# A change to a kernel

A Trainium2 kernel in raw Bass. Each change is traced through the code before it is run; then its result is given, and at the end why.

## The inputs

From the reference program:

~~~python
D_MODEL = 1024
BATCH = 1
SEQ = 256
DEPTH = 2
N_MIXERS = 2
N_CONV_LAYERS = (DEPTH + 1) // 2
N_MLA_LAYERS = DEPTH // 2
N_DENSE_LAYERS = (DEPTH + 1) // 2
N_MOE_LAYERS = DEPTH // 2
CONV_WIDTH = 3
N_HEADS = 8
QK_NOPE_DIM = 128
QK_ROPE_DIM = 64
QK_HEAD_DIM = QK_NOPE_DIM + QK_ROPE_DIM
V_HEAD_DIM = 128
Q_LORA_RANK = 384
KV_LORA_RANK = 256
ROPE_THETA = 10000.0
Q_BLOCK = 128
D_FF_DENSE = 2816
N_EXPERTS = 8
TOP_K = 2
D_FF_EXPERT = 2048
EPS = 1e-6
DEPTH_2 = 1
CHUNK = 64
MEM_LEN = 256
FOX_HEADS = 8
FOX_HEAD_DIM = 64
FOX_WIDTH = FOX_HEADS * FOX_HEAD_DIM
POOL_WIDTH = D_MODEL - FOX_WIDTH
POOL_WINDOWS = (2, 4, 8, 16)
POOL_GROUPS = len(POOL_WINDOWS)
POOL_GROUP_DIM = POOL_WIDTH // POOL_GROUPS
IN_COLS = 3 * FOX_WIDTH + POOL_WIDTH + FOX_HEADS
MEM_HEADS = 4
MEM_HEAD_DIM = 128
MEM_WIDTH = MEM_HEADS * MEM_HEAD_DIM
D_FF = ((-(-8 * D_MODEL // 3) + 255) // 256) * 256
_drawn_inputs = setup_inputs
def setup_inputs(seed=0):
    out = dict(first_inputs(seed))
    for name, value in second_inputs(seed + 1).items():
        if name != "x":
            out[name + "_2"] = value
    return out
def setup_inputs(seed=0):
    import zlib
    import numpy as np
    out = dict(_drawn_inputs(seed))
    spreads = {}
    factors = {'mla_q_a_norm': 8.0,
     'mla_kv_a_norm': 6.504,
     'mla_q_norm': 8.0,
     'mla_k_norm': 7.701,
     'g_q_fox_2': 6.218,
     'g_k_fox_2': 8.0,
     'g_mem_q_2': 8.0,
     'g_mem_kv_2': 8.0,
     'g_q_mem_2': 8.0,
     'g_k_mem_2': 8.0,
     'g_ffn_2': 8.0}
    for name, (base, spread) in spreads.items():
        noise = np.random.default_rng([zlib.crc32(name.encode()), seed]).standard_normal(out[name].shape)
        drawn = base * np.exp(spread * noise) if base else spread * noise
        out[name] = __import__('jax').numpy.asarray(drawn.astype(out[name].dtype))
    for name, factor in factors.items():
        out[name] = (out[name] * factor).astype(out[name].dtype)
    return out
~~~

## The kernel

This version passes the check below. Parts that the changes do not touch are left out, as marked.

~~~python
from contextlib import ExitStack
import concourse.bass as bass
import numpy as np
from concourse import mybir
P = 128
F32 = mybir.dt.float32
F32R = mybir.dt.float32r
I32 = mybir.dt.int32
ALU = mybir.AluOpType
ACT = mybir.ActivationFunctionType
AX = mybir.AxisListType
D = 1024
KD = D // P
T = 2
S = T * P
HALF = 512
# ... lines 17 to 20 left out
CHUNK = 2048
RING = 4
AHEAD = 3
HEADS, NOPE, ROPE = 8, 128, 64
QK = NOPE + ROPE
Q_RANK, KV_RANK = 384, 256
KQ, KKV = Q_RANK // P, KV_RANK // P
# ... lines 28 to 32 left out
FOX_HEADS, FOX_DIM = 8, 64
FOX = FOX_HEADS * FOX_DIM
WINDOWS = (2, 4, 8, 16)
MEM_HEADS, MEM_DIM = 4, 128
MEM = MEM_HEADS * MEM_DIM
NEG = -1e30
JOB_SCATTER, JOB_TURN, JOB_PUT, JOB_GATHER, JOB_GATE = (0, 1, 3, 4), (2, 5, 7, 11), 6, (8, 9), 10
JOBS, PROLOGUE_JOBS = 12, 4
# ... lines 41 to 46 stand in the diff
C_END = C_SEL + FOX_HEADS * P
def shape_constants():
    c = np.zeros((P, C_END), np.float32)
    row, col = np.arange(P)[:, None], np.arange(P)[None, :]
    c[:, C_IDENT:C_IDENT + P] = row == col
    for at in (0, 2 * P):
        c[:, C_MASK + at:C_MASK + at + P] = np.where(col <= row, 0.0, NEG)
# ... lines 54 to 57 left out
    c[:, C_FREQ:C_FREQ + ROPE // 2] = np.float32(10000.0) ** (
        -np.arange(0, ROPE, 2, dtype=np.float32) / np.float32(ROPE))
    c[:, C_TIE:C_TIE + E] = E - np.arange(E)
    for h in range(FOX_HEADS):
        c[h, C_SEL + h * P:C_SEL + (h + 1) * P] = -(FOX_DIM ** 0.5)
    bands = np.zeros((P, len(WINDOWS), T, S), np.float32)
    now = np.arange(S)[None, :]
    for g, w in enumerate(WINDOWS):
        for t in range(T):
# ... lines 67 to 72 stand in the diff
    ("q_nope", 1), ("k_nope", 1), ("g_mix_2", 8), ("g_q_fox", 1), ("g_k_fox", 1), ("pool_scale", 4),
    ("g_mem_q", 8), ("g_mem_kv", 8), ("g_q_mem", 1), ("g_k_mem", 1), ("g_ffn_2", 8)]
GAIN_AT = {name: sum(n for _, n in GAINS[:i]) for i, (name, _) in enumerate(GAINS)}
N_GAINS = sum(n for _, n in GAINS)
def weight_stream(A):
    def rows(w, k0, kn, c0, n):
        return w[k0 * P:(k0 + kn) * P, c0:c0 + n].rearrange("(k p) n -> p k n", p=P)
    def tall(name, w, k, c0, n):
        step = min(k, CHUNK // n)
# ... lines 82 to 90 left out
    for half in range(2):
# ... lines 92 to 116 left out
        g, part, half = c // 4, c // 2 % 2, c % 2
# ... lines 118 to 123 left out
def build(nc, A, out, upto=None):
# ... lines 125 to 132 left out
    with ExitStack() as ctx:
        sems = {}
        def sem(name):
            if name not in sems:
                sems[name] = ctx.enter_context(nc.semaphore(name))
            return sems[name]
        def sb(name, shape, dt=F32):
            return ctx.enter_context(nc.sbuf_tensor(name, shape, dt))
# ... lines 141 to 147 left out
        const = sb("const", [P, C_END])
        gain = sb("gain", [P, N_GAINS])
# ... lines 150 to 152 left out
        root = sb("root", [P, T])
        rinv = sb("rinv", [P, T])
        router = sb("router", [P, KD, E])
        router_hi = sb("router_hi", [P, KD, E], F32R)
        router_lo = sb("router_lo", [P, KD, E], F32R)
        forget_w = sb("forget_w", [P, KD, FOX_HEADS])
        forget_hi = sb("forget_hi", [P, KD, FOX_HEADS], F32R)
        forget_lo = sb("forget_lo", [P, KD, FOX_HEADS], F32R)
        forget_b = sb("forget_b", [P, FOX_HEADS])
# ... lines 162 to 169 stand in the diff
        overflow = sb("overflow", [1, 1], I32)
        ident = const[:, C_IDENT:C_IDENT + P]
        mask = const[:, C_MASK:C_MASK + 3 * P]
        earlier = const[:, C_BEFORE:C_BEFORE + P]
        upto_now = const[:, C_UPTO:C_UPTO + P]
        ones = const[:, C_ONES:C_ONES + P]
        iota = const[:, C_IOTA:C_IOTA + P]
        M = {}
        def region(**shapes):
            with ExitStack() as inner:
                for name, spec in shapes.items():
                    shape, dt = spec if isinstance(spec, tuple) else (spec, F32)
# ... lines 182 to 196 stand in the diff
        region(moe_g=[P, D], h=[P, T, D], logitsT=[E, S], rt=[P, 20, T, E], rc=[P, 8, T],
               slot_of=[P, T, 2 * E + 1], gate_of=[P, T, 2 * E + 1], most=[P, 2],
               pick=[P, T, P], put=[P, S], gslot=[P, 1],
               gT_hi=([P, KD, P], F32R), gT_lo=([P, KD, P], F32R), e_silu=[P, HALF], e_act=[P, HALF],
               eT_hi=([P, FE // P, P], F32R), eT_lo=([P, FE // P, P], F32R), y=[P, D])
        memory = dict(memT_hi=([P, KD, S], F32R), memT_lo=([P, KD, S], F32R), m_ss=[P, T], m_root=[P, T],
                      m_rinv=[P, T], mh_ss=[P, 2, T, MEM_HEADS], mh_root=[P, 2, T, MEM_HEADS],
# ... lines 204 to 213 stand in the diff
            return (v[:, :width], v[:, width:3 * width].rearrange("p (b n) -> p b n", b=2),
                    v[:, 3 * width:5 * width].rearrange("p (b n) -> p b n", b=2))
        M["mla_s"], M["mla_p"], M["mla_pT"] = scratch(M["tmp"], 3 * P)
        M["fox_s"], M["fox_p"], M["fox_pT"] = scratch(M["fox_tmp"], 3 * P)
        M["mem_s"], M["mem_p"], M["mem_pT"] = scratch(M["mem_tmp"], 4 * P)
        bank = [ctx.enter_context(nc.psum_tensor(f"bank{i}", [P, HALF], F32)) for i in range(8)]
# ... lines 220 to 234 left out
        def split_high(i, e, stream):
# ... lines 236 to 239 left out
            nc.scalar.activation(w_hi[:, slot, :n], raw[:, slot, :n], ACT.Copy).then_inc(stream.high, 1)
# ... lines 241 to 256 left out
        def before(part, signal):
            times, by = gives[signal]
            names = list(by)
            return times * sum(by[n] for n in names[:names.index(part)])
# ... lines 261 to 274 left out
        def g(name, k=0):
            return gain[:, GAIN_AT[name] + k:GAIN_AT[name] + k + 1]
# ... lines 277 to 279 left out
        def _(sp):
            sp.dma_start(ident, A["shape_const"][:, :P]).then_inc(sem("loaded_ident"), 16)
# ... lines 282 to 285 left out
            for i, (_, view, k, n) in enumerate(first[:min(ENDS1, MOE0)]):
                load(i, 0, W1, view, k, n)
                if i == 1:
                    sp.dma_start(const[:, P:], A["shape_const"][:, P:]).then_inc(sem("loaded_const"), 16)
# ... lines 290 to 312 left out
        def _(pool):
            def small(dst, src, name, scattered=False):
                pool.dma_start(dst, src, allow_slow_non_contiguous=scattered).then_inc(sem("loaded_" + name), 16)
# ... lines 316 to 345 left out
            small(router[:, :, :], A["moe_router"][0].rearrange("(k p) e -> p k e", p=P), "router")
            small(forget_w[:, :, :], A["w_in_2"][0][:, 3 * FOX + HALF:].rearrange("(k p) h -> p k h", p=P), "forget")
            small(forget_b[:, :], A["b_forget_2"][0:1, :].partition_broadcast(P), "forget")
            if "moe" in parts:
                pool.wait_ge(sem("x_updated"), before("mla", "x_updated") + 4)
# ... lines 351 to 360 stand in the diff
            A_ = nc.scalar.activation
            act.dma_start(M["gain_rows"][:KD, :], A["norm_mix"][0].rearrange("(k p) -> k p", p=P))\
# ... lines 363 to 384 left out
            def mean_square(p, src, ss, rt):
# ... lines 386 to 389 left out
                A_(rt[:, :], ss[:, :], ACT.Sqrt, bias=eps[:, :], scale=1.0 / D).then_inc(sem("root"), 1)
            def ffn(p, w):
# ... lines 392 to 395 left out
                def act_high(group):
                    nonlocal turned
                    for j in range(FF_GROUPS[group][1] // S):
                        act.wait_ge(sem("act_turned"), before(p, "act_turned") + turned + 1)
                        b = 4 + 2 * (group % 2) + j
                        A_(hi[:, 2 * turned:2 * turned + 2, :].rearrange("p k s -> p (k s)"), bank[b][:, :],
                           ACT.Copy).then_inc(sem("act_high"), 1)
# ... lines 403 to 418 left out
            def attention(p, n_heads, blocks, scale, turn, value_part, filler=None):
                st, s_, p_, pT = M[p + "_st"], M[p + "_s"], M[p + "_p"], M[p + "_pT"]
                width = blocks[-1][1]
                def exps(h):
# ... lines 423 to 425 left out
                    for t, (a, b) in enumerate(blocks):
                        ins = A_(p_[:, h % 2, a:b], s_[:, a:b], ACT.Exp, bias=st[:, h % 2, 1, t:t + 1],
                                 scale=scale, accum_out=st[:, h % 2, 2, t:t + 1])
                    ins.then_inc(sem("exps_done"), 1)
                def copy_turned(h):
                    act.wait_ge(sem("pT_turned"), before(p, "pT_turned") + h + 1)
                    if h >= 2:
                        act.wait_ge(sem("values_in_psum"), before(p, "values_in_psum") + h - 1)
                    A_(pT[:, h % 2, :], bank[7][:, :width], ACT.Copy).then_inc(sem("pT"), 1)
                def value_high(h):
                    act.wait_ge(sem("values_in_psum"), before(p, "values_in_psum") + h + 1)
                    dst, src = value_part(h, xT_hi)
                    A_(dst, src, ACT.Copy).then_inc(sem("value_high"), 1)
# ... lines 439 to 447 left out
            A_(gain[:, :KD], bank[0][:, :KD], ACT.Copy).then_inc(sem("gains_ready"), 1)
# ... lines 449 to 452 left out
            A_(gain[:, KD:], bank[7][:, KD:N_GAINS], ACT.Copy).then_inc(sem("gains_ready"), 1)
# ... lines 454 to 456 left out
            A_(sin[:, :, :], angle[:, 0, :, :], ACT.Sin).then_inc(sem("rope_tables"), 1)
            act.wait_ge(sem("rope_tables"), 1)
            A_(nsin[:, :, :], sin[:, :, :], ACT.Copy, scale=-1.0).then_inc(sem("rope_tables"), 1)
# ... lines 460 to 466 left out
            def conv_v_turned(half):
                for j in range(2):
                    act.wait_ge(sem("conv_v_turned"), 2 * half + j + 1)
                    k = 4 * half + 2 * j
                    A_(M["vT"][:, k:k + 2, 2:], bank[4 + j][:, :].rearrange("p (k s) -> p k s", k=2),
                       ACT.Copy).then_inc(sem("conv_vT"), 1)
# ... lines 473 to 490 left out
            if "mla" in parts:
                dn, q, kv, tmp = M["dn"], M["q"], M["kv"], M["tmp"]
                norm("mla", x, x_ready["mla"], GAIN_OF["mla"], xT_hi, sumsq, root)
                act.wait_ge(sem("rinv"), before("mla", "rinv") + 1)
# ... lines 495 to 501 left out
                for j in range(2):
                    used(w1, i + 2 * j + 1)
                    for t in range(T):
                        ins = A_(dn[:, t, j * n:(j + 1) * n], bank[2 * j + t][:, :n], ACT.Copy,
                                 scale=rinv[:, t:t + 1])
# ... lines 507 to 524 left out
                for pair in range(HEADS // 2):
                    w1.ahead(start_of["mla_ukv"] + pair // 2)
                    act.wait_ge(sem("mla_kv_done"), pair + 1)
# ... lines 528 to 532 left out
                act.wait_ge(sem("mla_k_squares"), HEADS // 2)
                act.wait_ge(sem("mla_k_bias"), 1)
                for t in range(T):
                    ins = A_(M["qk_root"][:, t, HEADS:], M["qk_ss"][:, t, HEADS:], ACT.Sqrt, bias=M["k_bias"][:, t:t + 1],
                             scale=1.0 / QK)
# ... lines 538 to 540 left out
                for pair in range(UQ_GROUPS):
                    act.wait_ge(W1.used, start_of["mla_uq"] + pair + 1)
                    for t in range(T):
                        ins = A_(q[:, t, pair * 2 * QK:(pair + 1) * 2 * QK], bank[2 * (pair % 2) + t][:, :2 * QK], ACT.Copy,
                                 scale=M["c_rinv"][:, t:t + 1])
                    ins.then_inc(sem("mla_q_done"), 1)
                    act.wait_ge(sem("mla_q_done"), pair + 1)
                    for h in (2 * pair, 2 * pair + 1):
                        for t in range(T):
                            at_ = HALF + ((h - in_junk) * T + t) * QK
# ... lines 551 to 557 left out
                def turn(h):
                    act.wait_ge(sem("mla_nope_turned"), h + 1)
                    if h >= 2:
                        act.wait_ge(sem("scores_in_psum"), before("mla", "scores_in_psum") + h - 1)
                    A_(M["qkT"][:, h % 2, :S], bank[4][:, :S], ACT.Copy, scale=g("q_nope"))
                    A_(M["qkT"][:, h % 2, S:], bank[4][:, S:], ACT.Copy, scale=g("k_nope")).then_inc(sem("mla_qkT"), 1)
# ... lines 564 to 568 left out
            if "moe" in parts:
                h_, rt, rc = M["h"], M["rt"], M["rc"]
                act.wait_ge(sem("loaded_router"), 16)
                A_(router_hi[:, :, :], router[:, :, :], ACT.Copy).then_inc(sem("router_high"), 1)
# ... lines 573 to 578 left out
                def job_high(job, e, dst):
                    act.wait_ge(sem("moe_job"), PROLOGUE_JOBS + job + 1 + JOBS * e)
                    A_(dst, bank[6 + job % 2][:, :], ACT.Copy).then_inc(sem("moe_job_high"), 1)
# ... lines 582 to 606 left out
                A_(M["y"][:, :], const[:, :D], ACT.Copy, scale=0.0).then_inc(sem("moe_y"), 1)
# ... lines 608 to 620 left out
            if "fox" in parts:
                act.wait_ge(W1.used, MOE0 + E * EXPERT_CHUNKS + over * (E * EXPERT_CHUNKS))
                w2.ahead(-AHEAD)
                z, cs = M["z"], M["cs"]
                norm("fox", x, x_ready["fox"], GAIN_OF["fox"], xT_hi, sumsq, root, lambda: w2.ahead(1 - AHEAD))
                act.wait_ge(sem("loaded_forget"), 32)
                A_(forget_hi[:, :, :], forget_w[:, :, :], ACT.Copy).then_inc(sem("forget_high"), 1)
                act.wait_ge(sem("rinv"), before("fox", "rinv") + 1)
                for j in range(2):
                    used(w2, 2 * j + 1)
                    for t in range(T):
                        ins = A_(z[:, t, j * HALF:(j + 1) * HALF], bank[2 * j + t][:, :], ACT.Copy,
                                 scale=rinv[:, t:t + 1])
# ... lines 634 to 637 left out
                for t in range(T):
                    A_(M["fox_tmp"][:, t * 2 * FOX:(t + 1) * 2 * FOX], z[:, t, :2 * FOX], ACT.Square)\
                        .then_inc(sem("fox_head_squares"), 1)
                act.wait_ge(sem("fox_sums"), T)
                A_(M["f_root"][:, :, :], M["f_ss"][:, :, :], ACT.Sqrt, bias=eps[:, :], scale=1.0 / FOX_DIM)\
                    .then_inc(sem("fox_qk_root"), 1)
                act.wait_ge(sem("forget_abs"), 1)
                A_(cs[:, 2, :, :], cs[:, 1, :, :], ACT.Exp).then_inc(sem("forget_exp"), 1)
                act.wait_ge(sem("forget_exp"), 1)
                A_(cs[:, 3, :, :], cs[:, 2, :, :], ACT.Ln, bias=ones[:, 0:1]).then_inc(sem("forget_ln"), 1)
# ... lines 648 to 660 stand in the diff
                        A_(xT_hi[:, KD // 2 + h - 1, :], bank[5][:, :S], ACT.Copy, scale=g("pool_scale", h - 1))\
                            .then_inc(sem("pool_high"), 1)
                    if h < len(WINDOWS):
# ... lines 664 to 666 left out
                        A_(M["mixed"][:, :], bank[4][:, :S], ACT.Copy).then_inc(sem("pool_mixed_copied"), 1)
# ... lines 668 to 683 left out
                def turned_pairs(dst, gname, signal, name):
                    for k in range(MEM_HEADS // 2):
                        act.wait_ge(sem(signal), k + 1)
                        A_(dst[:, 2 * k:2 * k + 2, :], bank[4 + k][:, :].rearrange("p (h s) -> p h s", h=2), ACT.Copy,
                           scale=g(gname)).then_inc(sem(name), 1)
                act.wait_ge(sem("mem_k_done"), 1)
                act.wait_ge(sem("value_low"), before("fox", "value_low") + FOX_HEADS)
# ... lines 691 to 714 left out
        def _(dve):
# ... lines 716 to 757 left out
            def ffn(p, w):
# ... lines 759 to 761 left out
                def act_low(group):
                    nonlocal turned
                    for j in range(FF_GROUPS[group][1] // S):
                        dve.wait_ge(sem("act_high"), before(p, "act_high") + turned + 1)
                        b = 4 + 2 * (group % 2) + j
                        pair = slice(2 * turned, 2 * turned + 2)
# ... lines 768 to 787 left out
            def attention(p, n_heads, blocks, scale, turn, add_bias, value_part, filler=None):
                st, s_, p_ = M[p + "_st"], M[p + "_s"], M[p + "_p"]
                def scores(h):
                    dve.wait_ge(sem("scores_in_psum"), before(p, "scores_in_psum") + h + 1)
# ... lines 792 to 806 left out
                def value_low(h):
                    dve.wait_ge(sem("value_high"), before(p, "value_high") + h + 1)
                    lo_, src = value_part(h, xT_lo)
                    hi_, _ = value_part(h, xT_hi)
                    V.tensor_tensor(lo_, src, hi_.bitcast(F32), ALU.subtract).then_inc(sem("value_low"), 1)
# ... lines 812 to 873 left out
                V.tensor_tensor(M["yT_lo"][:, part, :], M["conv_y"][:, :, :], M["yT_hi"][:, part, :].bitcast(F32),
                                ALU.subtract).then_inc(sem("conv_y_low"), 1)
# ... lines 876 to 884 left out
            if "mla" in parts:
                dn, q, kv, tmp, rp = M["dn"], M["q"], M["kv"], M["tmp"], M["rope"]
# ... lines 887 to 898 left out
                for b in range(3):
                    dve.wait_ge(sem("mla_c_high"), b + 1)
                    for at_, k in enumerate(LATENTS[b]):
                        gk = g("q_a", k) if k < KQ else g("kv_a", k - KQ)
                        ins = V.scalar_tensor_tensor(M["cT_lo"][:, k, :], bank[4 + b][:, at_ * S:(at_ + 1) * S],
                                                     gk, M["cT_hi"][:, k, :].bitcast(F32), ALU.mult, ALU.subtract)
                    ins.then_inc(sem("mla_c_low"), 1)
# ... lines 906 to 912 stand in the diff
                V.tensor_tensor(kr[:, :, :], kr[:, :, :], kt[:, :, :], ALU.add)
                dve.wait_ge(sem("mla_rope_squares"), 1)
# ... lines 915 to 928 left out
                def rotate_queries(pair):
                    dve.wait_ge(sem("mla_q_done"), pair + 1)
# ... lines 931 to 943 left out
                def scale_keys(t):
                    rk = M["qk_rinv"][:, t, HEADS:]
                    kh = kv[:, t, :].rearrange("p (h d) -> p h d", h=HEADS)
                    V.tensor_tensor(kh[:, :, :NOPE], kh[:, :, :NOPE], per_feature(rk, NOPE), ALU.mult)
                    ins = V.tensor_tensor(rp[:, t, HEADS:, :], kr[:, t, :].unsqueeze(1).broadcast_to([P, HEADS, ROPE]),
                                    per_feature(rk, ROPE), ALU.mult)
                    if t == T - 1:
                        ins.then_inc(sem("mla_heads_ready"), 1)
                inverse("mla_qk_root", "mla_qk_rinv", 1, M["qk_rinv"][:, :, HEADS:], M["qk_root"][:, :, HEADS:])
                for t in range(T):
                    rotate_queries(t)
                    scale_keys(t)
# ... lines 956 to 967 stand in the diff
                                                     mask[:, a:b], ALU.mult, ALU.add)
                    link(ins)
                def split_out(h):
                    w1.ahead(start_of["mla_out"] + h // 2 - AHEAD)
                attention("mla", HEADS, [(0, P), (P, 3 * P)], QK ** -0.5, turn, add_mask,
                          lambda h, o: (o[:, h, :], bank[VALUE_BANKS[h % 2]][:, :S]), split_out)
                residual("mla", w1, start_of["mla_out"] + 3, True)
# ... lines 975 to 1120 left out
            if "fox" in parts:
                z, cs = M["z"], M["cs"]
                w2.ahead(-AHEAD)
                norm("fox", lambda: w2.ahead(1 - AHEAD))
                dve.wait_ge(sem("forget_high"), 1)
                V.tensor_tensor(forget_lo[:, :, :], forget_w[:, :, :], forget_hi[:, :, :].bitcast(F32), ALU.subtract)\
                    .then_inc(sem("forget_low"), 1)
                w2.ahead(1)
# ... lines 1129 to 1135 stand in the diff
                    V.tensor_reduce(M["f_ss"][:, t, :],
                                    M["fox_tmp"][:, t * 2 * FOX:(t + 1) * 2 * FOX].rearrange("p (h d) -> p h d", h=2 * FOX_HEADS),
                                    AX.X, ALU.add).then_inc(sem("fox_sums"), 1)
                dve.wait_ge(sem("forget_logits"), 1)
                for t in range(T):
                    ins = V.scalar_tensor_tensor(cs[:, 0, t, :], bank[7][:, S + t * FOX_HEADS:S + (t + 1) * FOX_HEADS],
# ... lines 1142 to 1144 left out
                V.tensor_tensor(cs[:, 1, :, :], cs[:, 0, :, :], cs[:, 4, :, :], ALU.min).then_inc(sem("forget_abs"), 1)
# ... lines 1146 to 1153 left out
                def fox_group(j):
                    used(w2, 2 * j + 1)
                    for t in range(T):
                        ins = V.tensor_scalar(z[:, t, j * HALF:(j + 1) * HALF], bank[2 * (j % 2) + t][:, :],
# ... lines 1158 to 1160 left out
                dve.wait_ge(sem("forget_sum"), 1)
                summed = bank[7][:, :T * FOX_HEADS].rearrange("p (t h) -> p t h", t=T)
# ... lines 1163 to 1169 stand in the diff
                        dve.wait_ge(sem("pool_high"), h)
                        V.scalar_tensor_tensor(xT_lo[:, KD // 2 + h - 1, :], bank[5][:, :S], g("pool_scale", h - 1),
# ... lines 1172 to 1175 left out
                def add_forget(h, s_):
                    for t, (a, b) in enumerate(((0, P), (P, 3 * P))):
                        ins = V.scalar_tensor_tensor(s_[:, a:b], bank[6][:, a:b], cs[:, 4, t, h:h + 1], mask[:, a:b],
                                                     ALU.add, ALU.add)
# ... lines 1180 to 1186 stand in the diff
                mkv = M["mkv"]
                dve.wait_ge(W2.used, start_of["mem_kv"] + 4)
# ... lines 1189 to 1218 left out
        def _(pe):
            mm, turn_ = nc.tensor.matmul, nc.tensor.transpose
# ... lines 1221 to 1228 left out
            def tall(w, i, e, xh, xl, k0, kn, n, banks, start, stop, tokens=T, turned_for=None):
                wh, wl = weights(w, i, e)
                for k in range(kn):
                    if turned_for and k % 2 == 0:
                        pe.wait_ge(sem("xT_low"), before(turned_for, "xT_low") + (k0 + k) // 2 + 1)
                    for t in range(tokens):
                        tok = slice(t * P, (t + 1) * P)
# ... lines 1236 to 1239 left out
            def wide(w, i, e, xh, xl, k0, banks, start, stop, tokens=T, halves_signal=None):
                wh, wl = weights(w, i, e)
                for half in range(2):
                    for k in range(2):
                        for t in range(tokens):
                            tok = slice(t * P, (t + 1) * P)
# ... lines 1246 to 1264 left out
            def out_half(w, i, k0, half, start, stop):
                wh, wl = weights(w, i, 0)
                for k in range(2):
                    for t in range(T):
                        tok = slice(t * P, (t + 1) * P)
# ... lines 1270 to 1273 left out
            def out_beside(p, w):
                def beside(h):
                    if h % 2 == 1 and h >= 3:
                        c = (h - 3) // 2
                        pe.wait_ge(sem("value_low"), before(p, "value_low") + 2 * c + 2)
                        out_half(w, start_of[p + "_out"] + c, 2 * c, 0, c == 0, False)
                return beside
            def out_rest(p, w, chunks, n_heads):
                pe.wait_ge(sem("value_low"), before(p, "value_low") + n_heads)
# ... lines 1283 to 1288 left out
            def norm(p, src, ready):
                for b in range(4):
                    if b in (0, 2):
                        pe.wait_ge(sem(ready[b // 2][0]), ready[b // 2][1])
                    for k in (2 * b, 2 * b + 1):
                        for t in range(T):
                            at_ = ((k % 2) * T + t) * P
# ... lines 1296 to 1327 left out
            def attention(p, n_heads, blocks, turn, score, value, filler=None):
                def probabilities(h):
                    pe.wait_ge(sem("probs_ready"), before(p, "probs_ready") + h + 1)
                    if h:
                        pe.wait_ge(sem("pT"), before(p, "pT") + h)
# ... lines 1333 to 1339 left out
                def values(h):
                    pe.wait_ge(sem("pT"), before(p, "pT") + h + 1)
# ... lines 1342 to 1351 left out
            turn_(bank[0][:, :KD], M["gain_rows"][:KD, :], ident[:KD, :KD]).then_inc(sem("gains_turned"), 1)
# ... lines 1353 to 1363 left out
            for q_ in range(6):
                if bank_free[q_]:
                    pe.wait_ge(sem(bank_free[q_][0]), bank_free[q_][1])
                pair = (2 * (q_ % 2), 2 * (q_ % 2) + 1)
# ... lines 1368 to 1388 left out
            if "mla" in parts:
# ... lines 1390 to 1410 left out
                for c in range(2):
                    wh, wl = weights(W1, start_of["mla_ukv"] + c, 0)
                    for s in range(2):
                        if c:
                            pe.wait_ge(sem("mla_kv_done"), s + 1)
                        for k in range(KKV):
                            cols = slice(k * D + s * HALF, k * D + (s + 1) * HALF)
                            for t in range(T):
                                tok = slice(t * P, (t + 1) * P)
# ... lines 1420 to 1424 left out
                for j in range(UQ_GROUPS):
                    pe.wait_ge(sem(free[j][0]), free[j][1])
                    tall(W1, start_of["mla_uq"] + j, 0, cth, ctl, 0, KQ, 2 * QK, (2 * (j % 2), 2 * (j % 2) + 1), True, True)
                def turn(h):
                    pe.wait_ge(sem("mla_heads_ready"), max(h // 2, 1))
                    if h:
                        pe.wait_ge(sem("mla_qkT"), h)
                    for j, (src, c0) in enumerate(((q, h * QK), (kv, h * 2 * P))):
# ... lines 1433 to 1453 stand in the diff
                        pe.wait_ge(sem("mla_q_done"), UQ_GROUPS)
                    if h >= 2:
                        pe.wait_ge(sem("value_low"), before("mla", "value_low") + h - 1)
                    v = kv[:, :, h * 2 * P + P:(h + 1) * 2 * P]
                    pT = M["mla_pT"][:, h % 2, :]
                    b = bank[VALUE_BANKS[h % 2]]
                    mm(b[:, :S], v[:, 0, :], pT[:, :S], start=True, stop=False)
                    mm(b[:, P:S], v[:, 1, :], pT[:, S:], start=False, stop=True).then_inc(sem("values_in_psum"), 1)
# ... lines 1462 to 1464 left out
            if "moe" in parts:
# ... lines 1466 to 1480 left out
                mm(bank[1][:, E:2 * E], earlier, chosen[:, 1, :], start=False, stop=True).then_inc(sem("moe_placed"), 1)
                mm(bank[2][:, :E], ones, chosen[:, 0, :], start=True, stop=False)
                mm(bank[2][:, :E], ones, chosen[:, 1, :], start=False, stop=True).then_inc(sem("moe_counted"), 1)
# ... lines 1484 to 1574 left out
            if "fox" in parts:
                z, cs = M["z"], M["cs"]
# ... lines 1577 to 1585 left out
                def forget_product():
                    pe.wait_ge(sem("xT_low"), before("memkv", "xT_low") + 4)
                    pe.wait_ge(sem("forget_low"), 1)
                    for k in range(KD):
                        ins = three(bank[7][:FOX_HEADS, :S], forget_hi[:, k, :], forget_lo[:, k, :], xT_hi[:, k, :],
                                    xT_lo[:, k, :], k == 0, k == KD - 1)
                    ins.then_inc(sem("forget_product"), 1)
# ... lines 1593 to 1599 stand in the diff
                pe.wait_ge(sem("fox_heads_ready"), 2)
                for k in range(FOX_HEADS // 2):
                    if k >= 2:
                        pe.wait_ge(sem("fox_qkT"), k - 1)
                    for j in range(2):
                        for t in range(T):
                            c0 = j * FOX + k * P
                            ins = turn_(bank[4 + k % 2][:, (j * T + t) * P:(j * T + t + 1) * P], z[:, t, c0:c0 + P], ident)
# ... lines 1608 to 1620 left out
                pe.wait_ge(sem("forget_cT"), 2)
                def memory_product(quarter):
# ... lines 1623 to 1626 left out
                    if quarter == 4:
                        pe.wait_ge(sem("pool_low"), len(WINDOWS))
                    for k in (2 * half, 2 * half + 1):
                        row = 4 * (c % 2) + k
                        for t in range(T):
                            tok = slice(t * P, (t + 1) * P)
# ... lines 1633 to 1637 left out
                def beside(h):
                    if h == 0:
                        pe.wait_ge(sem("fox_vp_done"), 2)
                        pe.wait_ge(sem("loaded_pool"), 32)
                        pe.wait_ge(sem("fox_qkT"), FOX_HEADS // 2)
                    if h < len(WINDOWS):
# ... lines 1644 to 1651 stand in the diff
                        if h > 1:
                            pe.wait_ge(sem("pool_low"), h - 1)
                        mm(bank[5][:, :S], M["w_pool"][:, h - 1, :], M["mixed"][:, :], start=True, stop=True)\
# ... lines 1655 to 1657 left out
                def early_product(h):
                    if h == 2:
# ... lines 1660 to 1680 stand in the diff
                    for k in range(MEM_HEADS // 2):
                        for h in range(2):
                            for t in range(T):
                                ins = turn_(bank[4 + k][:, (h * T + t) * P:(h * T + t + 1) * P],
                                            src[:, t, (2 * k + h) * P:(2 * k + h + 1) * P], ident)
                        ins.then_inc(sem(name), 1)
                def before_out(c):
                    pe.wait_ge(sem("value_low"), before("fox", "value_low") + FOX_HEADS)
# ... lines 1689 to 1693 left out
            if "mem" in parts:
# ... lines 1695 to 1700 left out
                def score_m(h):
# ... lines 1702 to 1705 left out
                    ins.then_inc(sem("scores_in_psum"), 1)
                def value_m(h):
                    if h >= 2:
                        pe.wait_ge(sem("value_low"), before("mem", "value_low") + h - 1)
                    pT = M["mem_pT"][:, h % 2, :]
# ... lines 1711 to 1713 left out
                    ins.then_inc(sem("values_in_psum"), 1)
# ... lines 1715 to 1720 left out
def layout(inputs):
    const, bands = shape_constants()
# ... lines 1723 to 1729 left out
    A = {n[3:]: nc.dram_tensor(n, a.shape, mybir.dt.from_np(a.dtype), kind="ExternalInput").ap()
         for n, a in arrays.items()}
# ... lines 1732 to 1734 left out
~~~

## The check

Each version is built for the chip and then run in the instruction-level simulator with its race detector on. The run must end, and the outputs must be finite and agree with the reference within bounds. A version can fail by a data race, a semaphore race, a deadlock, NaN or inf, wrong values, a read of memory that it has not written, or a refusal by the build. The simulator fills memory that was never written with NaN and refuses most reads of bytes that still belong to an earlier tile. The race detector takes semaphore waits and drains, with what follows from them, as order. Queue order serves between TensorE's matmuls and transposes, except in the row-tile case below; on another engine it does not order a compute instruction's write after an earlier compute instruction's read, whatever the distance. It also counts as data races, when nothing orders them, two engines on one PSUM bank and 32-partition quadrant, reads included; two matmuls from different row tiles of one tiling mode into one bank and quadrant; and two Pool instructions in which different Q7 cores both read or both write the same 16 partitions, the cores being counted from each operand's start partition. A wait on an engine's compute instruction covers its earlier compute instructions. Most reads of SBUF or PSUM bytes last written under another tensor's name are refused, padding included.

## Change 1, to the kernel above

~~~diff
--- before.py
+++ after.py
@@ -41,6 +41,7 @@
 LATENTS = ((0, 1), (3, 4), (2,))
 UQ_GROUPS = HEADS // 2
 VALUE_BANKS = (1, 3)
+MLA_TMP = 5 * 3 * P
 SPLIT_BESIDE = (0, 2, 4)
 C_IDENT, C_MASK, C_BEFORE, C_UPTO, C_ONES, C_IOTA, C_FREQ, C_TIE, C_SEL = np.cumsum(
     [0, P, 3 * P, P, P, P, P, ROPE // 2, E]).tolist()
@@ -67,6 +68,7 @@
             then = t * P + np.arange(P)[:, None]
             inside = (then <= now) & (then > now - w)
             bands[:, g, t] = inside / np.minimum(now + 1, w) - (then == now)
+    bands = np.concatenate([bands[:, :, 0], bands[:, :, 1, P:]], axis=2)
     return c, bands.reshape(P, -1)
 GAINS = [
     ("norm_mix0", 8), ("norm_ffn0", 8), ("conv_w", 24), ("norm_mix1", 8), ("norm_ffn1", 8), ("q_a", 3), ("kv_a", 2),
@@ -162,8 +164,6 @@
         rope_g = sb("rope_g", [P, 2, ROPE])
         pos_i = sb("pos_i", [P, T], I32)
         pos_f = sb("pos_f", [P, T])
-        angle = sb("angle", [P, 2, T, ROPE // 2])
-        turns = sb("turns", [P, T, ROPE // 2])
         cos2 = sb("cos2", [P, T, 2, ROPE // 2])
         sin = sb("sin", [P, T, ROPE // 2])
         nsin = sb("nsin", [P, T, ROPE // 2])
@@ -182,15 +182,17 @@
                     M[name] = inner.enter_context(nc.sbuf_tensor(name, shape, dt))
         region(gain_rows=[P, P], conv_c=[P, T, HALF], conv_v=[P, T, HALF], conv_b=[P, T, HALF],
                vT=[P, KD, S + 2], conv_t=[P, S], conv_y=[P, 4, S],
-               yT_hi=([P, KD, S], F32R), yT_lo=([P, KD, S], F32R))
+               yT_hi=([P, KD, S], F32R), yT_lo=([P, KD, S], F32R),
+               angle=[P, 2, T, ROPE // 2], turns=[P, T, ROPE // 2])
+        angle, turns = M["angle"], M["turns"]
         for p in ("ffn1", "ffn2"):
             region(**{p + "_silu": [P, T, HALF], p + "_act": [P, T, HALF],
                       p + "_hi": ([P, KF, S], F32R), p + "_lo": ([P, KF, S], F32R)})
         region(dn=[P, T, DOWN_COLS], q=[P, T, HEADS * QK], kv=[P, T, HEADS * 2 * P],
-               rope=[P, T, 2 * HEADS, ROPE], tmp=[P, CHUNK], cT_hi=([P, KQ + KKV, S], F32R),
-               cT_lo=([P, KQ + KKV, S], F32R), qkT=[P, 2, 2 * S], ropeT=[ROPE, 2, 2 * S],
+               rope=[P, T, 2 * HEADS, ROPE], tmp=[P, MLA_TMP], cT_hi=([P, KQ + KKV, S], F32R),
+               cT_lo=([P, KQ + KKV, S], F32R), qkT=[P, 2, 2 * S], ropeQ=[P, 2, 2, S], ropeK=[P, 2, S],
                mla_st=[P, 2, 4, 2],
-               rope_cos=[P, 2, T, ROPE], rope_sin=[P, 2, T, ROPE], k_rot=[P, T, ROPE], k_turned=[P, T, ROPE],
+               rope_cos=[P, 2, T, ROPE], rope_sin=[P, 2, T, ROPE],
                k_bias=[P, T],
                c_ss=[P, 4], c_root=[P, 4], c_rinv=[P, 4], rope_ss=[P, T],
                qk_ss=[P, T, 2 * HEADS], qk_root=[P, T, 2 * HEADS], qk_rinv=[P, T, 2 * HEADS])
@@ -204,10 +206,10 @@
                       mh_rinv=[P, 2, T, MEM_HEADS], mem_st=[P, 2, 4, 2])
         region(mem=[P, T, D])
         region(mkv=[P, T, 2 * MEM], **memory,
-               z=[P, T, 3 * FOX + HALF], fqT=[P, FOX_HEADS // 2, S], fkT=[P, FOX_HEADS // 2, S],
-               mixed=[P, S], cs=[P, 6, T, FOX_HEADS], cT=[FOX_HEADS, S],
+               z=[P, T, 3 * FOX + HALF], fqT=[P, FOX_HEADS, S], fkT=[P, FOX_HEADS // 2, S],
+               mixed=[P, S], cs=[P, 6, T, FOX_HEADS], cT=[P, S],
                f_ss=[P, T, 2 * FOX_HEADS], f_root=[P, T, 2 * FOX_HEADS], f_rinv=[P, T, 2 * FOX_HEADS],
-               fox_st=[P, 2, 4, 2], fox_tmp=[P, CHUNK], bands=[P, len(WINDOWS), T, S], w_pool=[P, len(WINDOWS), P])
+               fox_st=[P, 2, 4, 2], fox_tmp=[P, CHUNK], bands=[P, len(WINDOWS), S + P], w_pool=[P, len(WINDOWS), P])
         region(mkv_=[P, T, 2 * MEM], **{name + "_": spec for name, spec in memory.items()},
                mkT=[P, MEM_HEADS, S], mq=[P, T, MEM], mqT=[P, MEM_HEADS, S], mem_tmp=[P, 5 * HALF])
         def scratch(v, width):
@@ -351,10 +353,16 @@
                 small(M["moe_g"][:, :], A["norm_ffn"][1:2, :].partition_broadcast(P), "moe_g")
             if "fox" in parts:
                 pool.wait_ge(sem("x_updated"), before("moe", "x_updated") + 4)
+                by_pair = M["fqT"].rearrange("p (k j) s -> p k j s", j=2)
+                for half in range(2):
+                    nc.gpsimd.memset(by_pair[FOX_DIM * (1 - half):FOX_DIM * (2 - half), :, half, :], 0.0)\
+                        .then_inc(sem("fox_cleared"), 1)
+                pool.wait_ge(sem("fox_cleared"), 2)
+                nc.gpsimd.memset(M["cT"][:, :], 0.0).then_inc(sem("fox_cleared"), 1)
                 pool.wait_ge(W2.high, 2)
                 small(M["mem"][:, :, :], A["mem_2"][0].rearrange("(t p) d -> p t d", p=P), "mem")
                 pool.wait_ge(W2.high, 4)
-                small(M["bands"][:, :, :, :].rearrange("p g t s -> p (g t s)"), A["shape_bands"], "pool")
+                small(M["bands"][:, :, :].rearrange("p g s -> p (g s)"), A["shape_bands"], "pool")
                 small(M["w_pool"][:, :, :], A["w_pool_2"][0].rearrange("g c d -> c g d"), "pool")
         @block.scalar
         def _(act):
@@ -648,13 +656,18 @@
                 w2.ahead(start_of["mem_kv"] - 3)
                 for k in range(FOX_HEADS // 2):
                     act.wait_ge(sem("fox_pair_turned"), k + 1)
-                    A_(M["fqT"][:, k, :], bank[4 + k % 2][:, :S], ACT.Copy, scale=g("g_q_fox"))
+                    if k == 0:
+                        act.wait_ge(sem("fox_cleared"), 3)
+                    for half in range(2):
+                        rows_ = slice(FOX_DIM * half, FOX_DIM * (half + 1))
+                        A_(M["fqT"][rows_, 2 * k + half, :], bank[4 + k % 2][rows_, :S], ACT.Copy,
+                           scale=gain[rows_, GAIN_AT["g_q_fox"]:GAIN_AT["g_q_fox"] + 1])
                     A_(M["fkT"][:, k, :], bank[4 + k % 2][:, S:], ACT.Copy, scale=g("g_k_fox"))\
                         .then_inc(sem("fox_qkT"), 1)
                 w2.ahead(start_of["mem_kv"] - 1)
                 def fox_value(h, o):
                     rows_ = slice(FOX_DIM * (h % 2), FOX_DIM * (h % 2 + 1))
-                    return o[rows_, h // 2, :], bank[h // 2 % 2][rows_, :S]
+                    return o[rows_, h // 2, :], bank[h % 2][rows_, :S]
                 def beside(h):
                     if 1 <= h <= len(WINDOWS):
                         act.wait_ge(sem("pool_mapped"), h)
@@ -906,7 +919,8 @@
                 inverse("mla_c_root", "mla_c_rinv", 1, M["c_rinv"][:, :], M["c_root"][:, :])
                 dve.wait_ge(sem("mla_dn"), 2)
                 dn_rope = dn[:, :, Q_RANK + KV_RANK:]
-                kr, kt = M["k_rot"], M["k_turned"]
+                kt, kr = (tmp[:, a:a + T * ROPE].rearrange("p (t d) -> p t d", t=T)
+                          for a in (MLA_TMP - 2 * T * ROPE, MLA_TMP - T * ROPE))
                 V.tensor_tensor(kr[:, :, :], dn_rope, cosT[:, 1, :, :], ALU.mult)
                 V.tensor_tensor(kt[:, :, :n2], dn_rope[:, :, n2:], sinT[:, 1, :, :n2], ALU.mult)
                 link(V.tensor_tensor(kt[:, :, n2:], dn_rope[:, :, :n2], sinT[:, 1, :, n2:], ALU.mult))
@@ -956,12 +970,20 @@
                 rotate_queries(2)
                 rotate_queries(3)
                 V.memset(M["mla_st"][:, :, :, :], 0.0)
+                for half in range(2):
+                    V.memset(M["ropeQ"][ROPE * (1 - half):ROPE * (2 - half), :, half, :], 0.0)
                 inverse("mla_qk_root", "mla_qk_rinv", 2, M["qk_rinv"][:, :, :HEADS], M["qk_root"][:, :, :HEADS])
                 def turn(h):
-                    dve.wait_ge(sem("mla_rope_turned"), h + 1)
-                    if h >= 2:
-                        dve.wait_ge(sem("scores_in_psum"), before("mla", "scores_in_psum") + h - 1)
-                    V.tensor_copy(M["ropeT"][:, h % 2, :], bank[5][:ROPE, :]).then_inc(sem("mla_ropeT"), 1)
+                    if h % 2:
+                        return
+                    dve.wait_ge(sem("mla_rope_turned"), h // 2 + 1)
+                    if h >= 4:
+                        dve.wait_ge(sem("scores_in_psum"), before("mla", "scores_in_psum") + h - 2)
+                    buf = h // 2 % 2
+                    for half in range(2):
+                        rows_ = slice(ROPE * half, ROPE * (half + 1))
+                        V.tensor_copy(M["ropeQ"][rows_, buf, half, :], bank[5][rows_, :S])
+                    V.tensor_copy(M["ropeK"][:, buf, :], bank[5][:, S:]).then_inc(sem("mla_ropeT"), 1)
                 def add_mask(h, s_):
                     for t, (a, b) in enumerate(((0, P), (P, 3 * P))):
                         ins = V.scalar_tensor_tensor(s_[:, a:b], bank[6][:, a:b], M["qk_rinv"][:, t, h:h + 1],
@@ -1129,7 +1151,8 @@
                 norm_low("memkv", "g_mem_kv", M["memT_lo"], M["memT_hi"])
                 inverse("root", "rinv", before("memkv", "rinv") + 1, M["m_rinv"][:, :], M["m_root"][:, :])
                 dve.wait_ge(sem("forget_product"), 1)
-                V.tensor_copy(M["cT"][:, :], bank[7][:FOX_HEADS, :S]).then_inc(sem("forget_cT"), 1)
+                dve.wait_ge(sem("fox_cleared"), 3)
+                V.tensor_copy(M["cT"][:FOX_HEADS, :], bank[7][:FOX_HEADS, :S]).then_inc(sem("forget_cT"), 1)
                 w2.ahead(3)
                 for t in range(T):
                     dve.wait_ge(sem("fox_head_squares"), t + 1)
@@ -1163,7 +1186,7 @@
                 V.tensor_copy(cs[:, 0, :, :], summed)
                 V.tensor_scalar(cs[:, 4, :, :], summed, FOX_DIM ** 0.5, None, ALU.mult).then_inc(sem("forget_sum_copied"), 1)
                 dve.wait_ge(sem("forget_sum_turned"), 1)
-                V.tensor_copy(M["cT"][:, :], bank[7][:FOX_HEADS, :S]).then_inc(sem("forget_cT"), 1)
+                V.tensor_copy(M["cT"][:FOX_HEADS, :], bank[7][:FOX_HEADS, :S]).then_inc(sem("forget_cT"), 1)
                 fox_group(3)
                 def beside(h):
                     if 1 <= h <= len(WINDOWS):
@@ -1180,7 +1203,7 @@
                     link(ins)
                 def fox_value(h, o):
                     rows_ = slice(FOX_DIM * (h % 2), FOX_DIM * (h % 2 + 1))
-                    return o[rows_, h // 2, :], bank[h // 2 % 2][rows_, :S]
+                    return o[rows_, h // 2, :], bank[h % 2][rows_, :S]
                 attention("fox", FOX_HEADS, [(0, P), (P, 3 * P)], FOX_DIM ** -0.5, lambda h: None, add_forget,
                           fox_value, beside)
                 w2.ahead(start_of["fox_out"])
@@ -1433,21 +1456,23 @@
                         for t in range(T):
                             ins = turn_(bank[4][:, (j * T + t) * P:(j * T + t + 1) * P], src[:, t, c0:c0 + P], ident)
                     ins.then_inc(sem("mla_nope_turned"), 1)
-                    if h:
-                        pe.wait_ge(sem("mla_ropeT"), h)
-                    for j in range(2):
-                        for t in range(T):
-                            ins = turn_(bank[5][:ROPE, (j * T + t) * P:(j * T + t + 1) * P],
-                                        M["rope"][:, t, j * HEADS + h, :], ident)
-                    ins.then_inc(sem("mla_rope_turned"), 1)
+                    if h % 2 == 0:
+                        if h:
+                            pe.wait_ge(sem("mla_ropeT"), h // 2)
+                        for j in range(2):
+                            for t in range(T):
+                                pair = M["rope"][:, t, j * HEADS + h:j * HEADS + h + 2, :]
+                                ins = turn_(bank[5][:, (j * T + t) * P:(j * T + t + 1) * P],
+                                            pair.rearrange("p h d -> p (h d)"), ident)
+                        ins.then_inc(sem("mla_rope_turned"), 1)
                 def score(h):
                     pe.wait_ge(sem("mla_qkT"), h + 1)
-                    pe.wait_ge(sem("mla_ropeT"), h + 1)
-                    qk, ro = M["qkT"][:, h % 2, :], M["ropeT"][:, h % 2, :]
+                    pe.wait_ge(sem("mla_ropeT"), h // 2 + 1)
+                    qk, rq, rk = M["qkT"][:, h % 2, :], M["ropeQ"][:, h // 2 % 2, h % 2, :], M["ropeK"][:, h // 2 % 2, :]
                     for t, (a, keys) in enumerate(((0, P), (P, S))):
                         tok = slice(t * P, (t + 1) * P)
                         mm(bank[6][:, a:a + keys], qk[:, tok], qk[:, S:S + keys], start=True, stop=False)
-                        ins = mm(bank[6][:, a:a + keys], ro[:, tok], ro[:, S:S + keys], start=False, stop=True)
+                        ins = mm(bank[6][:, a:a + keys], rq[:, tok], rk[:, :keys], start=False, stop=True)
                     ins.then_inc(sem("scores_in_psum"), 1)
                 def value(h):
                     if h == 0:
@@ -1593,7 +1618,7 @@
                 fox_group(1, forget_product)
                 pe.wait_ge(sem("forget_cT"), 1)
                 for t in range(T):
-                    ins = turn_(bank[7][:, S + t * FOX_HEADS:S + (t + 1) * FOX_HEADS], M["cT"][:, t * P:(t + 1) * P],
+                    ins = turn_(bank[7][:, S + t * FOX_HEADS:S + (t + 1) * FOX_HEADS], M["cT"][:FOX_HEADS, t * P:(t + 1) * P],
                                 ident[:FOX_HEADS, :FOX_HEADS])
                 ins.then_inc(sem("forget_logits"), 1)
                 fox_group(2)
@@ -1644,8 +1669,8 @@
                         if h:
                             pe.wait_ge(sem("pool_mixed_copied"), h)
                         zp = z[:, :, 3 * FOX + h * P:3 * FOX + (h + 1) * P]
-                        mm(bank[4][:, :S], zp[:, 0, :], M["bands"][:, h, 0, :], start=True, stop=False)
-                        mm(bank[4][:, P:S], zp[:, 1, :], M["bands"][:, h, 1, P:], start=False, stop=True)\
+                        mm(bank[4][:, :S], zp[:, 0, :], M["bands"][:, h, :S], start=True, stop=False)
+                        mm(bank[4][:, P:S], zp[:, 1, :], M["bands"][:, h, S:], start=False, stop=True)\
                             .then_inc(sem("pool_mixed"), 1)
                     if 1 <= h <= len(WINDOWS):
                         pe.wait_ge(sem("pool_mixed_copied"), h)
@@ -1660,21 +1685,19 @@
                         memory_product(0)
                 def score(h):
                     pe.wait_ge(sem("fox_qkT"), h // 2 + 1)
-                    rows_ = slice(FOX_DIM * (h % 2), FOX_DIM * (h % 2 + 1))
-                    qT, kT = M["fqT"][rows_, h // 2, :], M["fkT"][rows_, h // 2, :]
-                    sel = const[:FOX_HEADS, C_SEL + h * P:C_SEL + (h + 1) * P]
+                    qT, kT = M["fqT"][:, h, :], M["fkT"][:, h // 2, :]
+                    sel = const[:, C_SEL + h * P:C_SEL + (h + 1) * P]
                     for t, (a, keys) in enumerate(((0, P), (P, S))):
                         mm(bank[6][:, a:a + keys], qT[:, t * P:(t + 1) * P], kT[:, :keys], start=True, stop=False)
                         ins = mm(bank[6][:, a:a + keys], sel, M["cT"][:, :keys], start=False, stop=True)
                     ins.then_inc(sem("scores_in_psum"), 1)
                 def value(h):
-                    if h >= 4:
-                        pe.wait_ge(sem("value_low"), before("fox", "value_low") + h - 3)
-                    v = z[:, :, 2 * FOX + h * FOX_DIM:2 * FOX + (h + 1) * FOX_DIM]
-                    o = bank[h // 2 % 2][FOX_DIM * (h % 2):FOX_DIM * (h % 2 + 1), :]
-                    pT = M["fox_pT"][:, h % 2, :]
-                    mm(o[:, :S], v[:, 0, :], pT[:, :S], start=True, stop=False)
-                    mm(o[:, P:S], v[:, 1, :], pT[:, S:], start=False, stop=True).then_inc(sem("values_in_psum"), 1)
+                    if h >= 2:
+                        pe.wait_ge(sem("value_low"), before("fox", "value_low") + h - 1)
+                    v = z[:, :, 2 * FOX + h // 2 * P:2 * FOX + (h // 2 + 1) * P]
+                    b, pT = bank[h % 2], M["fox_pT"][:, h % 2, :]
+                    mm(b[:, :S], v[:, 0, :], pT[:, :S], start=True, stop=False)
+                    mm(b[:, P:S], v[:, 1, :], pT[:, S:], start=False, stop=True).then_inc(sem("values_in_psum"), 1)
                 attention("fox", FOX_HEADS, CAUSAL, early_product, score, value, beside)
                 memory_product(7)
                 def turn_memory(src, name):
~~~

### Trace

**Step 1, the hunks in order.**
- `MLA_TMP = 1920`.
- `bands` is cut to tile 0 (256 columns) plus tile 1's last 128.
- `angle` and `turns` move from persistent SBUF to the first region.
- MLA region: `tmp` 2048→1920, `ropeT` becomes `ropeQ` [P,2,2,S] and `ropeK` [P,2,S]; `k_rot` and `k_turned` go.
- Fox region: `fqT` has one slot per head, `cT` 128 rows, `bands` [P,4,384].
- Pool: three memsets on `fox_cleared`, and a reshaped `bands` DMA.
- ACT: `fqT` copied by halves after `fox_cleared` 3; values read from `bank[h % 2]`.
- DVE: `kt`, `kr` in `tmp`; `ropeQ` memsets; `turn` on even heads; `cT[:FOX_HEADS]` writes; values from `bank[h % 2]`.
- PE: paired rope transposes in bank 5, K=128 rope scores, `cT[:FOX_HEADS]` turned, new band slices, K=128 fox scores, 128-column value matmuls.

**Step 2, space.** In floats per partition, the MLA region was 18176 and is now: dn 1408, q 3072, kv 4096, rope 2048, tmp 1920, cT 2560, qkT 1024, ropeQ/K 1536, cos/sin 512, small 128, total 18304. Fox goes from 17686 to 18198. The largest region grows by 128 floats; the persistent part loses 128+64=192. The total shrinks.

**Step 3, bands.** Concatenating (P,4,256) with (P,4,128) gives 1536 columns, the size of the DMA target. Tile 1 with `now < 128` has `then > now` everywhere, so the dropped part was zero. `M["bands"][:, h, S:]` has 128 columns, matching `bank[4][:, P:S]`.

**Step 4, do `angle` and `turns` live long enough?** They sit at 10640..10832, inside `ffn1_lo` (7680..13312). ACT's `A_(sin..., angle...)` stands before the conv part. DVE writes `ffn1_lo` after `act_high`, a later ACT increment, which covers the Sin read. `turns` is consumed in making `angle`, which ACT must await. The lines that write them are left out; the printed order suffices for the overwrite.

**Step 5, `tmp` users.** `scratch(M["tmp"], 384)` takes 5·384=1920, an exact fit. ACT's query squares start at `HALF + ((h - in_junk) * T + t) * QK`. The value of `in_junk` is left out; with 5 the last piece ends at 512+6·192=1664, exactly where `kt` starts (1920−256). With 4 it would end at 2048 and overflow. Where key squares go is left out too. The printed lines show no collision.

**Step 6, `kt`/`kr` lifetime.** `kt` is 1664..1792, `kr` 1792..1920; the generator unpacks in that order. The first multiply writes all of `kr`, the next two all of `kt`, `link` orders the add. `kr` is last read in `scale_keys(1)`, which increments `mla_heads_ready`. Head 1's `pT` (1536..1920) is written by ACT after `pT_turned`, which PE reaches only after waiting for `mla_heads_ready` in `turn`. Ordered.

**Step 7, paired rope turn.**
- h=0: PE waits `mla_heads_ready` 1, transposes rope heads 0,1 and 8,9 into bank 5; rows 0..63 are the even head. `mla_rope_turned`=1. DVE copies rows 0..63 to `ropeQ[0,0]`, rows 64..127 to `ropeQ[0,1]`, keys to `ropeK[0]`; `mla_ropeT`=1.
- h=1: neither side acts; `score(1)` needs 1//2+1=1.
- h=4: PE waits `mla_ropeT` 2, so bank 5 is free. Head 5 belongs to the same pair, so `max(h // 2, 1)`=2 covers both. DVE waits 2 scores before reusing buffer 0, which heads 0 and 1 used.
- h=6: DVE waits 4 scores, heads 2 and 3 gone. PE waits 3. The final count is 4, and `score(7)` needs 4.

Every old `mla_ropeT` wait of h or h+1 has been replaced.

**Step 8, is the unused half of `ropeQ` zero?** For half 0 the memset takes rows 64..127 of slot 0, for half 1 rows 0..63 of slot 1, both buffers. The copies never touch those rows. PE's wait on `mla_ropeT` covers the earlier DVE memsets. K=128 then adds zero times finite keys. Its bytes lie at 16128 and above, past `ffn1` (13312).

**Step 9, Pool memsets.** Do different Q7 cores collide? The first starts at partition 64 (cores 0..3), the second at 0 (cores 0..3): disjoint partitions. The third covers 0..127, where core 4 writes 64..79 that core 0 wrote. The Trainium skill's GPSIMD page says Pool order does not order the cores against each other and asks for a semaphore wait before a read of what a different core wrote; the check also counts two writes of the same 16 partitions by different cores. Here `pool.wait_ge(sem("fox_cleared"), 2)` orders the third memset after the first two, and only the first two can give that count.

**Step 10, old contents under `fqT`.** It is 10328..12376, over MoE's `eT_lo` (9392..11440) and `y` (11440..12464). The memsets follow `x_updated` at `before("moe", ...) + 4`. The MoE tail is left out; the same count is the one that admits the `mem` load over `h`, and final x updates consume matmuls of `y`. No printed line reads these later.

**Step 11, `fqT` writes and score.** ACT writes rows 0..63 of head 2k and rows 64..127 of head 2k+1, the complement of the cleared rows. Bank, output and gain all start at 0 or 64. `fox_qkT` follows ACT's wait on 3, so PE sees copies and zeros.

**Step 12, `cT`.** DVE waits `fox_cleared` 3 before writing rows 0..7; PE waits `forget_cT` 2. Rows 8..127 are zero in `cT`, and `sel` comes from `np.zeros` with only row h set, loaded whole. The product is unchanged. Pool waits on `W2.high` only after the memsets, so the waits form no cycle there.

**Step 13, fox values.** h=0 writes bank 0, h=1 bank 1, all 128 rows; readers take their head's 64. At h=2, `value_low` ≥ 1 means head 0 has left bank 0; h=7 waits 6, head 5 has left bank 1. ACT precedes DVE through `value_high`. Bank 1 is now met at h=1 rather than 2: group 2's readers finished before `scores` on DVE, in front of `probs_ready`.

Could the stricter wait deadlock against `beside`? DVE's `beside(h)` waits for `pool_high` h, which needs PE's `beside(h)`. The loop bodies of `attention` are left out. MLA's PE filler already waits for `value_low` of h−1 at odd h, and MLA and mem values wait the same, so the helper supports a lag of two heads; a cycle would need DVE to put `value_low(h-2)` behind `beside(h)`. None is shown.

**Step 14, later aliases.** `mem_tmp` (9304..11864) overlaps z's tail and `fqT`; it overlapped old `fqT` and part of `fkT` before. Printed `mkT` work waits for all fox `value_low`, after every score.

**Step 15, weighing.** No fault was found. The riskiest new access is `kr` and `kt` inside `tmp`, whose neighbour ends at 1664 only if the unseen `in_junk` is 5; the overwrite by `mla_pT` is closed by `pe.wait_ge(sem("mla_heads_ready"), max(h // 2, 1))`. Next are the overlapping Pool memsets, closed by the wait on `fox_cleared` 2. The forecast is a pass, with the remaining doubt in the unseen `tmp` writes.

Verdict before the run: it passes the check (chance of passing: 83 in 100).

### Result

The version passed the check. It also gave the right result on a Trainium2 chip.

## Why change 1 passed

A near version failed with a data race:

~~~text
PsumBankConflict: PSUM bank conflict (core 0): PE WRITE(bank0) and the earlier Activation READ(bank0) both use PSUM bank 0, partitions 0-31, and nothing orders them: the earlier instruction is Activation instruction #648 and engine PE is only synchronized with Activation instructions through #647.
Prior Instruction I-2000 : ACT Activation wait:S[values_in_psum]>=13 out=[dt.float32r@xT_hi_set+512:[[2048, 64], [1, 256]]] in=[dt.float32@bank0_set:[[512, 64], [1, 256]], 0, 1, 0] func=ActivationFunctionType.Copy  update:S[value_high]++1
[cut]
~~~

From that version to this one:

~~~diff
--- before.py
+++ after.py
@@ -668,5 +668,5 @@
                 def fox_value(h, o):
                     rows_ = slice(FOX_DIM * (h % 2), FOX_DIM * (h % 2 + 1))
-                    return o[rows_, h // 2, :], bank[h // 2 % 2][rows_, h % 2 * S:(h % 2 + 1) * S]
+                    return o[rows_, h // 2, :], bank[h % 2][rows_, :S]
                 def beside(h):
                     if 1 <= h <= len(WINDOWS):
@@ -1204,5 +1204,5 @@
                 def fox_value(h, o):
                     rows_ = slice(FOX_DIM * (h % 2), FOX_DIM * (h % 2 + 1))
-                    return o[rows_, h // 2, :], bank[h // 2 % 2][rows_, h % 2 * S:(h % 2 + 1) * S]
+                    return o[rows_, h // 2, :], bank[h % 2][rows_, :S]
                 attention("fox", FOX_HEADS, [(0, P), (P, 3 * P)], FOX_DIM ** -0.5, lambda h: None, add_forget,
                           fox_value, beside)
@@ -1693,12 +1693,10 @@
                     ins.then_inc(sem("scores_in_psum"), 1)
                 def value(h):
-                    if h >= 4:
-                        pe.wait_ge(sem("value_low"), before("fox", "value_low") + h - 3)
+                    if h >= 2:
+                        pe.wait_ge(sem("value_low"), before("fox", "value_low") + h - 1)
                     v = z[:, :, 2 * FOX + h // 2 * P:2 * FOX + (h // 2 + 1) * P]
-                    b, at_ = bank[h // 2 % 2], h % 2 * S
-                    pT = M["fox_pT"][:, h % 2, :]
-                    mm(b[:, at_:at_ + S], v[:, 0, :], pT[:, :S], start=True, stop=False)
-                    mm(b[:, at_ + P:at_ + S], v[:, 1, :], pT[:, S:], start=False, stop=True)\
-                        .then_inc(sem("values_in_psum"), 1)
+                    b, pT = bank[h % 2], M["fox_pT"][:, h % 2, :]
+                    mm(b[:, :S], v[:, 0, :], pT[:, :S], start=True, stop=False)
+                    mm(b[:, P:S], v[:, 1, :], pT[:, S:], start=False, stop=True).then_inc(sem("values_in_psum"), 1)
                 attention("fox", FOX_HEADS, CAUSAL, early_product, score, value, beside)
                 memory_product(7)
~~~

The place most easily broken is the fox value product. It used to write only a head's own 64 rows, `bank[h // 2 % 2][FOX_DIM * (h % 2):...]`, so the two heads of a pair shared a bank in different 32-partition quadrants. Now `v` spans 128 columns and each product writes all 128 partitions.

The near version kept both heads of a pair in `bank[h // 2 % 2]`, at different columns, and made PE wait only from `h >= 4`, for `value_low` at `h - 3`. Its message shows ACT reading 64 rows of bank 0 after `values_in_psum>=13`. With 8 MLA heads before, that is fox head 4, and the output `xT_hi_set+512` is slot 4 // 2 = 2. The PE write is cut from the message. It is likely head 5, which waited for only two fox values, heads 0 and 1.

Disjoint columns do not help. The check's rule and the PSUM page both count bank and quadrant.

In this version adjacent heads alternate between `bank[h % 2]`. Head h meets head h-2 in its bank, and `pe.wait_ge(sem("value_low"), before("fox", "value_low") + h - 1)` requires that head's DVE read, which itself follows ACT's through `value_high`. Head 5 goes to bank 1 and waits for 4, so head 3 has left it.

The trace in hindsight. The forecast was right. Step 13 decided it: full-height writes, `bank[h % 2]`, and the wait at `h - 1`, with head 7 waiting for 6. It did not say that the old sharing had been safe by quadrants. The region totals 18304 and 18198, the `kt` start at 1664 and the `mla_ropeT` counts recompute. Steps 4, 5, 10 and 13 leaned on left-out lines: the writer of `turns`, `in_junk`, the MoE tail and the `attention` loop bodies. The pass settles the `tmp` and deadlock doubts for the simulator, and the correct chip result agrees.

To carry over. When a matmul output is widened from half the partitions to all of them, recheck every neighbour that shared its PSUM bank by quadrant. Between two engines on one bank and quadrant, separate columns give no protection, so the wait distance must fit the bank choice.
